# Two-layer trunk with gated-linear and windowed attention, memory cross-attention and MLPs

A Trainium2 kernel in Tile, and a series of changes to it. Each change is traced through the code, then its result is given.

The kernel streams every weight matrix except the small gate matrix `wg` through one list of items. The main loop loads item i + LOAD_AHEAD with a DMA, runs any preparatory sum for item i + PREP_AHEAD, splits item i + SPLIT_AHEAD into a rounded high part and a remainder, and then issues item i's matmuls. ScalarE and VectorE make the splits, TensorE multiplies the high and low parts into PSUM banks of tags main and aux, and generators in `tasks` advance a step at a time for norms and attention. For seven of its eight blocks, the down projection uses a seven-product block scheme whose weight sums are built in place in the sum and b12 tiles. Tile supplies the semaphores and the slots, while the order of the Python calls decides which tile each name means.

## The inputs

The reference program's inputs, by name, type and shape:

~~~text
x: float32 [1, 256, 2048]
mem: float32 [1, 256, 2048]
mem_norm_g: float32 [2048]
attn_norm_g: float32 [2, 2048]
w_in_gla: float32 [1, 2048, 5648]
w_gate_up: float32 [1, 16, 1024]
b_gate: float32 [1, 1024]
gla_out_norm_g: float32 [1, 384]
w_in_swa: float32 [1, 2048, 2432]
sinks: float32 [1, 24]
w_mem_kv: float32 [2, 2048, 1024]
w_out: float32 [2, 2048, 2048]
mlp_norm_g: float32 [2, 2048]
w_up: float32 [2, 2048, 8192]
w_down: float32 [2, 8192, 2048]
final_norm_g: float32 [2048]
~~~

## The kernel

This version passes the check below.

~~~python
from contextlib import ExitStack
import numpy as np
import concourse.bass as bass
import concourse.tile as tile
from concourse import mybir
from concourse.masks import make_identity
from concourse._compat import with_exitstack
F32 = mybir.dt.float32
F32R = mybir.dt.float32r
AF = mybir.ActivationFunctionType
ALU = mybir.AluOpType
AX = mybir.AxisListType.X
P = 128
T = 256
D = 2048
NK = 16
EPS = 1e-5
XSCALE = 128.0 ** -0.5
WIDE = 2048
WR = 3
LOAD_AHEAD = 7
PREP_AHEAD = 3
SPLIT_AHEAD = 2
MEM_AT = (4, 6, 7)
WARM = 14
GLA_ORDER = []
for _h in range(4):
    GLA_ORDER += [("k", _h, 0), ("k", _h, 1), ("q", _h, 0), ("q", _h, 1)]
    if _h:
        GLA_ORDER += [("g", _h - 1, j) for j in range(3)]
GLA_ORDER += [("x", j, 0) for j in range(4)] + [("g", 3, j) for j in range(3)]
def gla_col(job):
    kind, h, j = job
    return {"q": 256 * h + 128 * j, "k": 1024 + 256 * h + 128 * j,
            "g": 3584 + 384 * h + 128 * j, "x": 5136 + 128 * h}[kind]
SWA_COLS = [1536, 1664, 1792] + [1920 + 128 * j for j in range(4)] + [128 * j for j in range(12)]
OUT_ROWS = [[0, 1, 2, 3, 4, 5, 6, 7, 8, 12, 13, 14, 15, 9, 10, 11],
            [12, 13, 14, 15, 0, 1, 2, 3, 4, 5, 6, 7, 8, 9, 10, 11]]
A21, A11, A22, A12, S3, GG, S2, S4 = range(8)
FAST = [(A11, "B11", 0, True, [(0, 0, 1)]),
        (GG, "T1", 1, True, [(1, 1, -1)]),
        (S2, "T2", 0, False, [(0, 1, -1)]),
        (S4, "B22", 1, False, [(0, 1, -1)]),
        (S3, "T3", 0, False, [(1, 1, -1)]),
        (A22, "T4", 0, False, [(1, 0, 1)]),
        (A12, "B21", 1, True, [(0, 0, 1)])]
class Item:
    def __init__(self, src, width, split=None, mm=None, into=None, tile=None, prep=None, use=None,
                 then=None):
        self.src, self.width, self.split, self.mm = src, width, split, mm
        self.into, self.tile, self.prep, self.use, self.then = into, tile, prep, use, then
@with_exitstack
def trunk_kernel(ctx: ExitStack, tc: tile.TileContext, a, out):
    nc = tc.nc
    pe, act, dve, pool_e = nc.tensor, nc.scalar, nc.vector, nc.gpsimd
    cp = ctx.enter_context(tc.tile_pool(name="cp", bufs=1))
    sp = ctx.enter_context(tc.tile_pool(name="sp", bufs=1))
    wp = ctx.enter_context(tc.tile_pool(name="wp", bufs=4))
    tp = ctx.enter_context(tc.tile_pool(name="tp", bufs=3))
    ps = ctx.enter_context(tc.tile_pool(name="ps", bufs=4, space=bass.MemoryType.PSUM))
    def bank(tag, name):
        return ps.tile([P, 512], F32, tag=tag, name=name)
    act.preload_act_table_set("natural_log_exp_and_others")
    def vec(name, shape, queue):
        t = cp.tile(shape, F32, name=name + "_sb")
        queue.dma_start(t, a[name])
        return t
    gains = vec("gains", [P, 5, NK], act)
    G_MEM, G_ATT, G_MLP = 0, 1, 3
    o_gain = vec("o_gain", [P, 3], pool_e)
    sinks = vec("sinks", [P, 24], pool_e)
    ones = cp.tile([P, P], F32, name="ones")
    dve.memset(ones, 1.0)
    shift = cp.tile([P, 1], F32, name="shift")
    dve.memset(shift, float(-22.5 * np.log(2.0)))
    ident = cp.tile([P, P], F32, name="ident")
    make_identity(nc, ident)
    warm = bank("aux", "warm")
    for i in range(WARM):
        pe.matmul(warm[:, 0:P], ones, ones, start=True, stop=True)
    def split_slot(which, name):
        pool = sp if which == "A" else S["phase"].pool
        return [pool.tile([P, 2 * T], F32R, tag=f"{which}{c}", name=f"{name}{c}") for c in range(NK)]
    def split_scaled(dst, src, g):
        act.activation(dst[:, 0:T], src, AF.Copy, scale=g)
        dve.scalar_tensor_tensor(dst[:, T:2 * T], src, g, dst[:, 0:T].bitcast(F32), ALU.mult, ALU.subtract)
    def split_plain(dst, src):
        act.activation(dst[:, 0:T], src, AF.Copy)
        dve.tensor_tensor(dst[:, T:2 * T], src, dst[:, 0:T].bitcast(F32), ALU.subtract)
    class Stats:
        def __init__(self, name):
            self.name = name
            self.ss = cp.tile([P, 2, 4], F32, tag="st_ss", name=name + "_ss", bufs=2)
        def add(self, t, g, src):
            junk = tp.tile([P, 512], F32, tag="junk", name=self.name + "_sq", bufs=1)
            act.activation(junk, src, AF.Square, accum_out=self.ss[:, t, g:g + 1])
        def finish(self, t=slice(0, 2)):
            n = self.name
            v = tp.tile([P, 2], F32, tag="st_v", name=n + "_v", bufs=2)[:, t]
            dve.tensor_reduce(v, self.ss[:, t, :], AX, ALU.add)
            self.tok = inv_sqrt(n, v, 1.0 / D)
            return self.tok
        def spread(self):
            r = cp.tile([P, T], F32, tag="rs", name=self.name + "_rs", bufs=2)
            dve.tensor_copy(r, spread(self.tok, self.name))
            return r
    def spread(tok, name):
        b = bank("aux", name + "_ps")
        for t in range(2):
            w = tp.tile([P, P], F32, tag="st_w", name=f"{name}_w{t}", bufs=2)
            dve.tensor_scalar(w, ones, tok[:, t:t + 1], None, ALU.mult)
            pe.matmul(b[:, t * P:(t + 1) * P], w, ident, start=True, stop=True)
        return b[:, 0:T]
    def inv_sqrt(name, src, scale, r=None, v=None, w=None):
        if r is None:
            k = src.shape[1]
            r = cp.tile([P, 2], F32, tag="is_r", name=name + "_r", bufs=4)[:, 0:k]
            v = tp.tile([P, 2], F32, tag="is_v", name=name + "_v", bufs=2)[:, 0:k]
            w = tp.tile([P, 2], F32, tag="is_w", name=name + "_w", bufs=2)[:, 0:k]
        dve.tensor_scalar(v, src, scale, EPS, ALU.mult, ALU.add)
        act.activation(w, v, AF.Ln, scale=2.0 ** -45)
        act.activation(r, w, AF.Exp, scale=-0.5, bias=shift[:, 0:1])
        dve.scalar_tensor_tensor(w, v, -0.5, r, ALU.mult, ALU.mult)
        dve.tensor_tensor(w, w, r, ALU.mult)
        dve.scalar_tensor_tensor(r, w, 1.5, r, ALU.add, ALU.mult)
        return r
    tasks = []
    def fm_items(name, src, rhs, done, parts=1):
        st = {}
        n = NK // parts
        def part(i):
            def mm(wh, wl):
                if i == 0:
                    st["acc"] = bank("main", name + "_acc")
                acc = st["acc"]
                r = rhs()
                for k in range(n):
                    if k == 8:
                        step_tasks()
                    kk = n * i + k
                    rk = r[kk]
                    pe.matmul(acc, wh[:, k * P:(k + 1) * P], rk, start=kk == 0, stop=False, skip_group_check=True)
                    pe.matmul(acc[:, T:2 * T], wl[:, k * P:(k + 1) * P], rk[:, 0:T], start=False, stop=kk == NK - 1,
                              skip_group_check=True)
                if i == parts - 1:
                    done(acc)
            return Item(src[:, i * n * P:(i + 1) * n * P], n * P, mm=mm)
        return [part(i) for i in range(parts)]
    def tm_items(name, src, n, lhs, done, order=None, parts=(4, 4, 4, 4), tag="main"):
        order = order or list(range(NK))
        st = {}
        def part(c, per):
            def mm(wh, wl):
                if c == 0:
                    st["acc"] = [bank(tag, f"{name}_acc{t}") for t in range(2)]
                r = lhs()
                for t in range(2):
                    if t == 1 and per == 4:
                        step_tasks()
                    for k in range(per):
                        rk = r[order[c + k]]
                        h, l = wh[:, k * n:(k + 1) * n], wl[:, k * n:(k + 1) * n]
                        acc = st["acc"][t][:, 0:n]
                        hi, lo = rk[:, t * P:(t + 1) * P], rk[:, T + t * P:T + (t + 1) * P]
                        pe.matmul(acc, hi, h, start=c + k == 0, stop=False)
                        pe.matmul(acc, hi, l, start=False, stop=False)
                        pe.matmul(acc, lo, h, start=False, stop=c + k == NK - 1)
                if c + per == NK:
                    done(st["acc"])
            return Item(src[c // 4][:, c % 4 * n:(c % 4 + per) * n], per * n, mm=mm)
        return [part(sum(parts[:i]), per) for i, per in enumerate(parts)]
    def combine(acc, name):
        u = S["phase"].pool.tile([P, T], F32, tag="u", name=name + "_u", bufs=2)
        act.activation(u, acc[:, T:2 * T], AF.Copy)
        t = S["phase"].pool.tile([P, T], F32, tag="t", bufs=4, name=name + "_t")
        dve.tensor_tensor(t, acc[:, 0:T], u, ALU.add)
        return t
    S = {}
    def put_out(c, src):
        S["os"][c] = S["phase"].pool.tile([P, 2 * T], F32R, tag=f"B{c}", name=f"os{c}")
        split_plain(S["os"][c], src)
    class Phase:
        def __init__(self, name):
            self.cm = tc.tile_pool(name=name, bufs=1)
            self.pool = self.cm.__enter__()
        def close(self):
            self.cm.__exit__(None, None, None)
    mkv = {}
    dp = ctx.enter_context(tc.tile_pool(name="dp", bufs=1, space=bass.MemoryType.DRAM))
    kept = [dp.tile([P, 1024], F32, name=f"kept_{n}") for n in ("mk", "mv")]
    def new_mkv(layer):
        pool = S["phase"].pool
        mkv[layer] = [pool.tile([P, 4, T], F32, tag="mk", name=f"mk{layer}"),
                      pool.tile([P, 2, 512], F32, tag="mv", name=f"mv{layer}")]
    def flat(layer, i):
        return mkv[layer][i].rearrange("p a b -> p (a b)")
    def keep_mkv():
        for i in range(2):
            act.dma_start(kept[i], flat(1, i))
    def fetch_mkv():
        new_mkv(1)
        for i in range(2):
            act.dma_start(flat(1, i), kept[i])
    def act_item(src, first, n, key, gain, start=None):
        def split(raw):
            if start:
                start()
            for j in range(n):
                c = first + j
                split_scaled(S[key][c], raw[:, j * T:(j + 1) * T], gains[:, gain, c:c + 1])
        if key == "ms":
            return Item(src, n * T, split=split)
        st = []
        def into():
            st.append(S["phase"].pool.tile([P, n * T], F32, tag=f"B{first // 2}", name=f"xraw{first}"))
            return st[0]
        return Item(src, n * T, split=split, into=into, tile=lambda: st[0])
    def mem_items():
        def start():
            S["ms"] = split_slot("B", "ms")
        return [act_item(a["mem"][:, 4 * T * i:4 * T * (i + 1)], 4 * i, 4, "ms", G_MEM, None if i else start)
                for i in range(4)]
    def mem_stat_items():
        def item(t, i):
            def split(raw):
                if t == i == 0:
                    S["mem_st"] = Stats("mem")
                for j in range(2):
                    S["mem_st"].add(t, 2 * i + j, raw[:, j * 512:(j + 1) * 512])
                if t == i == 1:
                    S["mem_st"].finish()
            return Item(a["mem_tok"][t, :, i * 1024:(i + 1) * 1024], 1024, split=split)
        return [item(t, i) for t in range(2) for i in range(2)]
    def x_task():
        for _ in range(2):
            yield
        for t in range(2):
            for g in range(4):
                x[t][g] = cp.tile([P, 512], F32, name=f"x{t}{g}")
                act.dma_start(x[t][g], a["x_tok"][t, :, g * 512:(g + 1) * 512])
                if g % 1 == 1 - 1:
                    yield
        S["st"] = Stats("ax0")
        for t in range(2):
            for g in range(4):
                S["st"].add(t, g, x[t][g])
            yield
        S["st"].finish()
    def mem_halves(layer):
        hs = []
        def mv_done(accs):
            if layer == 1:
                S["mem_r"] = S["mem_st"].spread()
            new_mkv(layer)
            for t in range(2):
                act.activation(mkv[layer][1][:, t, :], accs[t], AF.Copy, scale=S["mem_st"].tok[:, t:t + 1])
        hs += tm_items(f"mv{layer}", a["w_mv"][layer], 512, lambda: S["ms"], mv_done)
        for c in range(4):
            def mk_done(acc, c=c):
                t = combine(acc, f"mk{layer}{c}")
                dve.tensor_tensor(mkv[layer][0][:, c, :], t, S["mem_r"], ALU.mult)
                if (layer, c) == (1, 3):
                    keep_mkv()
            hs += fm_items(f"mk{layer}{c}", a["w_mk"][layer, c], lambda: S["ms"], mk_done)
        return hs
    def xattn_task(layer, h, xq):
        yield
        yield
        pool = S["phase"].pool
        mk, mv = mkv[layer]
        b = bank("aux", f"xs{layer}{h}")
        s3 = b.rearrange("p (t m) -> p t m", t=2)
        for t in range(2):
            pe.matmul(s3[:, t, :], xq[:, t * P:(t + 1) * P], mk[:, h, :], start=True, stop=True)
        nm = pool.tile([P, 2], F32, tag="xnm", name="xnm", bufs=2)
        dve.tensor_reduce(nm, s3, AX, ALU.max)
        dve.tensor_scalar(nm, nm, -XSCALE, None, ALU.mult)
        p = pool.tile([P, 2, T], F32, tag="xp", name="xp", bufs=1)
        d = pool.tile([P, 2], F32, tag="xd", name="xd", bufs=2)
        for t in range(2):
            act.activation(p[:, t, :], s3[:, t, :], AF.Exp, bias=nm[:, t:t + 1], scale=XSCALE, accum_out=d[:, t:t + 1])
        dve.reciprocal(d, d)
        for t in range(2):
            dve.tensor_scalar(p[:, t, :], p[:, t, :], d[:, t:t + 1], None, ALU.mult)
        yield
        yield
        yield
        b = bank("aux", f"xt{layer}{h}")
        for m in range(2):
            for t in range(2):
                pe.transpose(b[:, m * T + t * P:m * T + (t + 1) * P], p[:, t, m * P:(m + 1) * P], ident)
        pt = pool.tile([P, 2, T], F32, tag="xpt", name="xpt", bufs=1)
        act.activation(pt.rearrange("p m t -> p (m t)"), b, AF.Copy)
        yield
        yield
        b = bank("aux", f"xo{layer}{h}")
        for m in range(2):
            pe.matmul(b[:, 0:T], mv[:, m, h * P:(h + 1) * P], pt[:, m, :], start=m == 0, stop=m == 1)
        put_out(12 + h, b[:, 0:T])
    def gla_halves():
        hs = []
        def v_done(g):
            def f(accs):
                if g == 0:
                    S["v"] = S["phase"].pool.tile([P, 2, 1552], F32, name="v")
                for t in range(2):
                    act.activation(S["v"][:, t, g * 388:(g + 1) * 388], accs[t][:, 0:388], AF.Copy,
                                   scale=S["st"].tok[:, t:t + 1])
                if g == 3:
                    tasks.append(gate_task())
            return f
        vs = [tm_items(f"v{g}", a["w_v"][g], 388, lambda: S["xs"], v_done(g), parts=(2, 2, 4, 4, 4) if g < 2 else (4,) * 4)
              for g in range(4)]
        for i, cs in enumerate(((0,), (2,), (4, 6), (8, 10), (12, 14))):
            hs += [act_item(a["x"][:, c * T:(c + 2) * T], c, 2, "xs", G_ATT) for c in cs] + [vs[0][i], vs[1][i]]
        rest = vs[2] + vs[3]
        extra = mem_items() + mem_stat_items()
        for i in range(8):
            hs.append(rest[i])
            if i in MEM_AT:
                hs.append(extra.pop(0))
        def proj_done(job, idx):
            kind, h, j = job
            def f(acc):
                pool = S["phase"].pool
                if idx == 0:
                    S["r"] = S["st"].spread()
                    S["os"] = {}
                t = combine(acc, f"p{idx}")
                if kind == "k":
                    if j == 0:
                        S["kT", h] = pool.tile([P, 2, T], F32, tag="kT", name=f"kT{h}", bufs=2)
                    dve.tensor_tensor(S["kT", h][:, j, :], t, S["r"], ALU.mult)
                elif kind == "q":
                    if j == 0:
                        S["qT", h] = pool.tile([P, 2, T], F32, tag="qT", name=f"qT{h}", bufs=2)
                    dve.scalar_tensor_tensor(S["qT", h][:, j, :], t, 1.0 / 16, S["r"], ALU.mult, ALU.mult)
                    if j == 1:
                        tasks.append(gla_task(h))
                elif kind == "g":
                    sg = S["phase"].pool.tile([P, T], F32, tag="t", bufs=4, name=f"sg{idx}")
                    dve.tensor_tensor(t, t, S["r"], ALU.mult)
                    act.activation(sg, t, AF.Abs)
                    act.activation(sg, sg, AF.Exp, scale=-1.0)
                    act.activation(sg, sg, AF.Ln, bias=1.0)
                    dve.scalar_tensor_tensor(sg, t, 0.0, sg, ALU.min, ALU.subtract)
                    act.activation(sg, sg, AF.Exp)
                    dve.tensor_tensor(sg, t, sg, ALU.mult)
                    dve.scalar_tensor_tensor(sg, S["on", h][:, j, :], o_gain[:, j:j + 1], sg, ALU.mult, ALU.mult)
                    put_out(3 * h + j, sg)
                else:
                    xq = pool.tile([P, T], F32, tag="xq", name=f"xq0{h}", bufs=2)
                    dve.tensor_tensor(xq, t, S["r"], ALU.mult)
                    tasks.append(xattn_task(0, h, xq))
            return f
        for idx, job in enumerate(GLA_ORDER):
            if idx == 4:
                hs += mem_halves(1) + mem_halves(0)
            hs += fm_items(f"p{idx}", a["w_gla"][idx], lambda: S["xs"], proj_done(job, idx))
            for _ in range(2):
                if extra and idx < 4:
                    hs.append(extra.pop(0))
        return hs
    def gate_task():
        yield
        yield
        pool = S["phase"].pool
        glr = pool.tile([17, T], F32, name="glr")
        dve.memset(glr, 1.0)
        b = bank("aux", "glr_ps")
        for t in range(2):
            pe.transpose(b[0:16, t * P:(t + 1) * P], S["v"][:, t, 1536:1552], ident)
        dve.tensor_copy(glr[0:16, :], b[0:16, 0:T])
        S["glr"] = glr
    def gla_task(h):
        pool = S["phase"].pool
        def tmp(name, shape, bufs=1):
            return pool.tile(shape, F32, tag=name, name=f"{name}{h}", bufs=bufs)
        wg = tmp("wg", [17, T], 2)
        pool_e.dma_start(wg, a["wg"][:, h * T:(h + 1) * T])
        b = bank("aux", f"pre{h}")
        for c in range(2):
            pe.matmul(b[:, c * T:(c + 1) * T], wg[:, c * P:(c + 1) * P], S["glr"],
                      start=True, stop=True)
        e = tmp("gl_e", [P, 512])
        act.activation(e, b, AF.Abs)
        act.activation(e, e, AF.Exp, scale=-1.0)
        act.activation(e, e, AF.Ln, bias=1.0)
        dve.scalar_tensor_tensor(e, b, 0.0, e, ALU.min, ALU.subtract)
        cs = tmp("gl_cs", [P, 2, 2, P])
        for s in range(4):
            dve.tensor_tensor_scan(cs[:, s // 2, s % 2, :], ones, e[:, s * P:(s + 1) * P], 0.0, ALU.mult, ALU.add)
        xb = tmp("gl_xb", [P, 2])
        dve.tensor_tensor(xb, cs[:, :, 0, 127], cs[:, :, 0, 63], ALU.subtract)
        dve.tensor_scalar(xb, xb, 1.0 / 16, None, ALU.mult)
        ex = S["phase"].pool.tile([P, 2, P], F32, tag="t", bufs=4, name=f"ex{h}")
        for c in range(2):
            act.activation(ex[:, c, :], cs[:, c, 1, :], AF.Exp, bias=xb[:, c:c + 1], scale=1.0 / 16)
        be = e.rearrange("p (c t i) -> p c t i", c=2, t=2)
        for c in range(2):
            for t in range(2):
                dve.tensor_scalar(be[:, c, t, :], cs[:, c, t, :], cs[:, c, t, 63:64], None, ALU.subtract)
        eq = tmp("gl_eq", [P, 2, T])
        act.activation(eq.rearrange("p c i -> p (c i)"), e, AF.Exp, scale=1.0 / 16)
        act.activation(e, e, AF.Exp, scale=-1.0 / 16)
        qT, kT = S["qT", h], S["kT", h]
        dve.tensor_tensor(kT.rearrange("p c i -> p (c i)"), kT.rearrange("p c i -> p (c i)"), e, ALU.mult)
        dve.tensor_tensor(eq.rearrange("p c i -> p (c i)"), qT.rearrange("p c i -> p (c i)"),
                          eq.rearrange("p c i -> p (c i)"), ALU.mult)
        dve.tensor_tensor(qT[:, :, P:T], qT[:, :, P:T], ex, ALU.mult)
        dve.tensor_copy(qT[:, :, 0:P], eq[:, :, 0:P])
        yield
        yield
        yield
        b = bank("aux", f"ga{h}")
        for c in range(2):
            pe.matmul(b[:, 0:T], kT[:, c, 0:P], qT[:, c, :], start=c == 0, stop=c == 1)
        for c in range(2):
            pe.matmul(b[:, T:T + P], kT[:, c, P:T], eq[:, c, P:T], start=c == 0, stop=c == 1)
        at = tmp("gl_at", [P, 384])
        act.activation(at, b[:, 0:384], AF.Copy)
        for o in (0, T):
            pool_e.affine_select(at[:, o:o + P], at[:, o:o + P], [[1, P]], ALU.is_ge, 0.0, base=0, channel_multiplier=-1)
        yield
        yield
        on = tmp("gl_on", [P, 3, T], 2)
        sq = []
        for j in range(3):
            b = bank("aux", f"go{h}{j}")
            col = h * 384 + j * P
            pe.matmul(b[:, 0:T], S["v"][:, 0, col:col + P], at[:, 0:T], start=True, stop=False, skip_group_check=True)
            pe.matmul(b[:, P:T], S["v"][:, 1, col:col + P], at[:, T:T + P], start=False, stop=True,
                      skip_group_check=True)
            act.activation(on[:, j, :], b[:, 0:T], AF.Copy)
            sq.append(S["phase"].pool.tile([P, T], F32, tag="sq", name=f"gsq{h}{j}", bufs=2))
            act.activation(sq[j], b[:, 0:T], AF.Square)
            if j:
                dve.tensor_tensor(sq[0], sq[0], sq[j], ALU.add)
        yield
        yield
        b = bank("aux", f"gn{h}")
        pe.matmul(b[:, 0:T], ones, sq[0], start=True, stop=True)
        r = tmp("gl_r", [P, T])
        inv_sqrt(f"go{h}", b[:, 0:T], 1.0 / 384, r, *[S["phase"].pool.tile([P, T], F32, tag="t", bufs=4, name=f"go{h}_{z}") for z in "vw"])
        yield
        for j in range(3):
            dve.tensor_tensor(on[:, j, :], on[:, j, :], r, ALU.mult)
        S["on", h] = on
    def start_swa():
        pool = S["phase"].pool
        dist = pool.tile([P, 384], F32, name="dist")
        for o, base in ((0, 0), (P, P), (T, 0)):
            pool_e.iota(dist[:, o:o + P], [[-1, P]], base=base, channel_multiplier=1,
                        allow_small_or_imprecise_dtypes=True)
        big = 3.0e32
        for o in (0, T):
            pool_e.affine_select(dist[:, o:o + P], dist[:, o:o + P], [[-1, P]], ALU.is_ge, big, base=0,
                                 channel_multiplier=1)
        pool_e.affine_select(dist[:, P:T], dist[:, P:T], [[1, P]], ALU.is_gt, big, base=0, channel_multiplier=-1)
        S["dist"] = dist
        S["kd"] = [pool.tile([P, T], F32, name=f"kd{g}") for g in range(3)]
        S["vt"] = pool.tile([P, 2, 256], F32, name="vt")
        S["os"] = {}
        fetch_mkv()
    def kv_task(c, t):
        lo, hi = slice(0, 64), slice(64, P)
        kd = S["kd"]
        if c == 0:
            dve.tensor_copy(kd[0][lo, :], t[lo, :])
            dve.tensor_copy(kd[1][hi, :], t[hi, :])
            act.dma_start(kd[0][hi, :], t[lo, :])
            act.dma_start(kd[1][lo, :], t[hi, :])
        elif c == 1:
            dve.tensor_copy(kd[2][lo, :], t[lo, :])
            act.dma_start(kd[2][hi, :], t[lo, :])
        if c == 0:
            return
        for _ in range(3):
            yield
        b = bank("aux", f"vt{c}")
        for i in range(2):
            pe.transpose(b[:, i * P:(i + 1) * P], t[:, i * P:(i + 1) * P], ident)
        dve.tensor_copy(S["vt"][:, :, (c - 1) * P:c * P], b.rearrange("p (i f) -> p i f", i=4)[:, 0:2, :])
    def swa_task(c, q):
        pool = S["phase"].pool
        yield
        yield
        g = c // 4
        kd, dist = S["kd"][g], S["dist"]
        nm = pool.tile([P, 2, 2], F32, tag="wnm", name="wnm", bufs=3)
        d = pool.tile([P, 2, 2], F32, tag="wd", name="wd", bufs=3)
        es = pool.tile([P, 2, 2], F32, tag="wes", name="wes", bufs=3)
        pp = pool.tile([P, 2, 384], F32, tag="wp", name="wp", bufs=4)
        for i in range(2):
            h = 2 * c + i
            r = slice(64 * i, 64 * i + 64)
            b = bank("aux", f"ws{h}")
            pe.matmul(b[:, 0:P], q[r, 0:P], kd[r, 0:P], start=True, stop=True)
            pe.matmul(b[:, P:384], q[r, P:T], kd[r, :], start=True, stop=True)
            slope = float(np.exp2(np.float32(-8.0 * (h + 1) / 24)))
            dve.scalar_tensor_tensor(pp[:, i, :], dist, -slope, b[:, 0:384], ALU.mult, ALU.add)
        dve.tensor_reduce(nm[:, :, 0], pp[:, :, 0:P], AX, ALU.max)
        dve.tensor_reduce(nm[:, :, 1], pp[:, :, P:384], AX, ALU.max)
        sk = sinks[:, 2 * c:2 * c + 2].unsqueeze(2).to_broadcast([P, 2, 2])
        dve.tensor_tensor(nm, nm, sk, ALU.max)
        dve.tensor_tensor(es, sk, nm, ALU.subtract)
        dve.tensor_scalar(nm, nm, -1.0, None, ALU.mult)
        act.activation(es, es, AF.Exp)
        for i in range(2):
            for t, cols in ((0, slice(0, P)), (1, slice(P, 384))):
                act.activation(pp[:, i, cols], pp[:, i, cols], AF.Exp, bias=nm[:, i, t:t + 1],
                               accum_out=d[:, i, t:t + 1])
        dve.tensor_tensor(d, d, es, ALU.add)
        dve.reciprocal(d, d)
        for i in range(2):
            for t, cols in ((0, slice(0, P)), (1, slice(P, 384))):
                dve.tensor_scalar(pp[:, i, cols], pp[:, i, cols], d[:, i, t:t + 1], None, ALU.mult)
        yield
        yield
        yield
        pt = pool.tile([P, 2, 384], F32, tag="wpt", name="wpt", bufs=3)
        for i in range(2):
            b = bank("aux", f"wt{c}{i}")
            for j in range(3):
                pe.transpose(b[:, j * P:(j + 1) * P], pp[:, i, j * P:(j + 1) * P], ident)
            act.activation(pt[:, i, :], b[:, 0:384], AF.Copy)
        yield
        yield
        b = bank("aux", f"wo{c}")
        vt = S["vt"][:, :, 64 * (g + 1):64 * (g + 2)]
        for i in range(2):
            o = slice(64 * i, 64 * i + 64)
            pe.matmul(b[o, 0:T], vt[:, 0, :], pt[:, i, 0:T], start=True, stop=False, skip_group_check=True)
            pe.matmul(b[o, P:T], vt[:, 1, :], pt[:, i, T:384], start=False, stop=True, skip_group_check=True)
        put_out(c, b[:, 0:T])
    def swa_halves():
        hs = []
        def done(idx):
            def f(acc):
                if idx == 0:
                    S["phase"].close()
                    S["phase"] = Phase("swa")
                pool = S["phase"].pool
                if idx == 0:
                    S["st"].finish()
                    S["r"] = S["st"].spread()
                    start_swa()
                t = combine(acc, f"s{idx}")
                if idx < 3:
                    kv = pool.tile([P, T], F32, tag="kv", name=f"kv{idx}", bufs=3)
                    dve.tensor_tensor(kv, t, S["r"], ALU.mult)
                    tasks.append(kv_task(idx, kv))
                elif idx < 7:
                    q = pool.tile([P, T], F32, tag="xq", name=f"xq1{idx}", bufs=3)
                    dve.tensor_tensor(q, t, S["r"], ALU.mult)
                    tasks.append(xattn_task(1, idx - 3, q))
                else:
                    q = pool.tile([P, T], F32, tag="q", name=f"q{idx}", bufs=4)
                    dve.scalar_tensor_tensor(q, t, 0.125, S["r"], ALU.mult, ALU.mult)
                    tasks.append(swa_task(idx - 7, q))
            return f
        jobs = [fm_items(f"s{idx}", a["w_swa"][idx], lambda: S["xs"], done(idx), 2 if idx < 3 else 1)
                for idx in range(len(SWA_COLS))]
        return [j[0] for j in jobs[0:3]] + [j[1] for j in jobs[0:3]] + [j[0] for j in jobs[3:]]
    def add_residual(g, accs):
        for t in range(2):
            dve.tensor_tensor(x[t][g], accs[t], x[t][g], ALU.add)
    def norm_task(g, name, gain):
        if g == 0:
            S["xs"] = split_slot("A", name)
            S["st"] = Stats(name)
        for t in range(2):
            S["st"].add(t, g, x[t][g])
        yield
        for j in range(0, 4, 2):
            b = bank("aux", f"{name}t{g}{j}")
            for i in range(2):
                for t in range(2):
                    pe.transpose(b[:, i * T + t * P:i * T + (t + 1) * P], x[t][g][:, (j + i) * P:(j + i + 1) * P], ident)
            for i in range(2):
                c = 4 * g + j + i
                split_scaled(S["xs"][c], b[:, i * T:(i + 1) * T], gains[:, gain, c:c + 1])
    def out_halves(layer):
        hs = []
        for g in range(4):
            def done(accs, g=g):
                add_residual(g, accs)
                tasks.append(norm_task(g, f"mx{layer}", G_MLP + layer))
            hs.append(tm_items(f"o{layer}{g}", a["w_out"][layer, g], 512, lambda: S["os"], done, OUT_ROWS[layer]))
        return hs[0][0:3] + hs[1][0:3] + hs[0][3:] + hs[1][3:] + hs[2] + hs[3]
    def mlp_halves(layer):
        unit = {}
        making = {}
        wd = a["w_down"]
        def open_phase():
            S["phase"].close()
            S["phase"] = Phase(f"mlp{layer}")
            S["st"].finish()
        def up(n):
            def done(accs):
                p = S["phase"].pool.tile([P, 2, 512], F32, tag="relu", name=f"p{layer}{n}", bufs=1)
                for t in range(2):
                    act.activation(p[:, t, :], accs[t], AF.Relu, scale=S["st"].tok[:, t:t + 1])
                making[n] = hid_task(n, p)
                tasks.append(making[n])
            its = tm_items(f"u{layer}{n}", a["w_up"][layer, n], 512, lambda: S["xs"], done, tag="main" if n < 2 else "aux")
            if n == 0:
                begin = its[0].mm
                def first_mm(wh, wl):
                    open_phase()
                    begin(wh, wl)
                its[0].mm = first_mm
            return its
        def hid_task(n, p):
            pool = S["phase"].pool
            yield
            yield
            q = pool.tile([P, 8, T], F32, tag="sq", name=f"q{layer}{n}", bufs=1)
            for o in (0, 2):
                b = bank("aux", f"h{layer}{n}{o}")
                for j in range(2):
                    t, half = {A21: (1, 0), A11: (0, 0), A22: (1, 1), A12: (0, 1)}[o + j]
                    for c in range(2):
                        col = (2 * half + c) * P
                        pe.transpose(b[:, j * T + c * P:j * T + (c + 1) * P], p[:, t, col:col + P], ident)
                act.activation(q[:, o:o + 2, :].rearrange("p o c -> p (o c)"), b, AF.Square)
            yield
            yield
            u = pool.tile([P, 7, 512], F32R, tag="hid", name=f"hid{layer}{n}", bufs=3)
            if n // 2 < 7:
                dve.tensor_tensor(q[:, S3:GG + 1, :], q[:, A11:A22 + 1, :], q[:, A21:A21 + 1, :].to_broadcast([P, 2, T]),
                                  ALU.subtract)
                dve.scalar_tensor_tensor(q[:, S2, :], q[:, GG, :], -1.0, q[:, A11, :], ALU.mult, ALU.subtract)
                dve.scalar_tensor_tensor(q[:, S4, :], q[:, S2, :], -1.0, q[:, A12, :], ALU.mult, ALU.subtract)
                first, ops = 1, 7
            else:
                first, ops = 0, 4
            act.activation(u[:, 0:ops, 0:T], q[:, first:first + ops, :], AF.Copy)
            dve.tensor_tensor(u[:, 0:ops, T:2 * T], q[:, first:first + ops, :], u[:, 0:ops, 0:T].bitcast(F32),
                              ALU.subtract)
            unit[n] = u
            del making[n]
        def operand(n, o, c):
            if n in making:
                for _ in making[n]:
                    pass
            if n // 2 < 7:
                o -= 1
            u = unit[n]
            return u[:, o, c * P:(c + 1) * P], u[:, o, T + c * P:T + (c + 1) * P]
        def products(acc, n, o, wh, wl, first, last):
            for c in range(2):
                hi, lo = operand(n, o, c)
                h, l = wh[:, c * 512:(c + 1) * 512], wl[:, c * 512:(c + 1) * 512]
                pe.matmul(acc, hi, h, start=first and c == 0, stop=False, skip_group_check=True)
                pe.matmul(acc, hi, l, start=False, stop=False, skip_group_check=True)
                pe.matmul(acc, lo, h, start=False, stop=last and c == 1, skip_group_check=True)
        sums, held = {}, {}
        def down_fast(e):
            def block(pair, name):
                return wd[layer, e, 2 * pair + int(name[2]) - 1, int(name[1]) - 1]
            def item(idx, pair):
                o, name, which, first, uses = FAST[idx]
                def mm(wh, wl):
                    if pair not in sums:
                        sums[pair] = {}
                    if which not in sums[pair]:
                        sums[pair][which] = bank("main", f"d{layer}{e}{pair}{which}")
                    acc = sums[pair][which]
                    for u in range(2):
                        cols = slice(1024 * u, 1024 * u + 1024)
                        products(acc, 2 * e + u, o, wh[:, cols], wl[:, cols], first and u == 0, u == 1)
                    def take():
                        for t, col, sign in uses:
                            dst = x[t][2 * pair + col]
                            if sign > 0:
                                dve.tensor_tensor(dst, acc, dst, ALU.add)
                            else:
                                dve.tensor_tensor(dst, dst, acc, ALU.subtract)
                    later.append([0, take])
                def tile_of(kind):
                    return lambda: held[kind, pair, e]
                def new(kind):
                    def f():
                        held[kind, pair, e] = S["phase"].pool.tile([P, WIDE], F32, tag=f"{kind}{pair}",
                                                                name=f"{kind}{layer}{e}{pair}")
                        return held[kind, pair, e]
                    return f
                def plus(other):
                    return lambda: pool_e.dma_start(held["sum", pair, e], block(pair, other), accum_op=ALU.add)
                def first_sum():
                    s1 = held["sum", pair, e]
                    dve.tensor_tensor(s1, s1, held["b12", pair, e], ALU.add)
                def third_sum(raw):
                    s3 = held["b12", pair, e]
                    dve.tensor_tensor(s3, s3, raw, ALU.add)
                if name == "B11":
                    return Item(block(pair, "B11"), WIDE, mm=mm, into=new("sum"), tile=tile_of("sum"))
                if name == "T1":
                    return Item(block(pair, "B12"), WIDE, mm=mm, into=new("b12"), tile=tile_of("sum"),
                                prep=first_sum, then=plus("B22"))
                if name == "T2":
                    return Item(None, WIDE, mm=mm, tile=tile_of("sum"), then=plus("B21"))
                if name == "T4":
                    return Item(None, WIDE, mm=mm, tile=tile_of("sum"))
                if name == "T3":
                    return Item(None, WIDE, mm=mm, tile=tile_of("b12"))
                if name == "B22":
                    return Item(block(pair, "B22"), WIDE, mm=mm, use=third_sum)
                return Item(block(pair, name), WIDE, mm=mm)
            return [item(idx, pair) for idx in range(7) for pair in range(2)]
        LAST = [(A11, A21), (A12, A22)]
        def down_plain(g):
            st = {}
            def part(i):
                def mm(wh, wl):
                    if i == 0:
                        if (layer, g) == (1, 0):
                            S["gfin"] = []
                            f = S["phase"].pool.tile([P, WIDE], F32, tag="sum0", name="gfin")
                            act.dma_start(f, a["g_fin"])
                            S["gfin"] = [f[:, z * 512:(z + 1) * 512] for z in range(4)]
                        st["acc"] = [bank("main", f"d{layer}7{g}_acc{t}") for t in range(2)]
                    for t in range(2):
                        if t == 1:
                            step_tasks()
                        for u in range(2):
                            cols = slice(1024 * u, 1024 * u + 1024)
                            products(st["acc"][t], 14 + u, LAST[i][t], wh[:, cols], wl[:, cols], i == u == 0, i == u == 1)
                    if i == 1:
                        add_residual(g, st["acc"])
                        finish(g)
                return Item(wd[layer, 7, g, i], WIDE, mm=mm)
            return [part(i) for i in range(2)]
        def finish(g):
            if layer == 0:
                tasks.append(norm_task(g, "ax1", G_ATT + 1))
            else:
                if g == 0:
                    S["st"] = Stats("fin")
                for t in range(2):
                    S["st"].add(t, g, x[t][g])
                    dve.tensor_tensor(x[t][g], x[t][g], S["gfin"][g], ALU.mult)
        def last_group(hs, at):
            f = [None] * 4
            acc = {}
            def fetch(i):
                def split(raw):
                    f[i] = [[sp.tile([P, 512], F32R, tag=f"A{4 * i + 2 * z + k}", name=f"f{i}{z}{k}") for k in range(2)]
                            for z in range(2)]
                    for k in range(2):
                        r = raw[:, k * 512:(k + 1) * 512]
                        act.activation(f[i][0][k], r, AF.Copy)
                        dve.tensor_tensor(f[i][1][k], r, f[i][0][k].bitcast(F32), ALU.subtract)
                j, u = i // 2, i % 2
                return Item(wd[layer, 7, 3, j][:, 1024 * u:1024 * (u + 1)], 1024, split=split)
            def part(t, i):
                def mm(wh, wl):
                    if i == 0:
                        acc[t] = bank("main", f"last_acc{t}")
                    for c in range(2):
                        hi, lo = operand(14 + i % 2, LAST[i // 2][t], c)
                        h, l = f[i][0][c], f[i][1][c]
                        pe.matmul(acc[t], hi, h, start=i == 0 and c == 0, stop=False)
                        pe.matmul(acc[t], hi, l, start=False, stop=False)
                        pe.matmul(acc[t], lo, h, start=False, stop=i == 3 and c == 1)
                    if i == 3:
                        dve.tensor_tensor(x[t][3], acc[t], x[t][3], ALU.add)
                        S["st"].add(t, 3, x[t][3])
                        final(t)
                return Item(None, 0, mm=mm)
            for i in range(4):
                hs.insert(at + 2 * i, fetch(i))
            hs += [part(t, i) for t in range(2) for i in range(4)]
        def final(t):
            r = S["st"].finish(slice(t, t + 1))
            for g in (0, 2, 1, 3):
                o = x[t][g]
                if g == 3:
                    dve.scalar_tensor_tensor(o, o, r, S["gfin"][3], ALU.mult, ALU.mult)
                elif g == 2:
                    act.activation(o, o, AF.Copy, scale=r)
                else:
                    dve.tensor_scalar(o, o, r, None, ALU.mult)
                nc.sync.dma_start(out[t, :, g * 512:(g + 1) * 512], o)
        def woven(us, ds, tail):
            hs, m = [], len(ds) - tail
            for i, u in enumerate(us):
                hs.append(u)
                hs += ds[m * i // len(us):m * (i + 1) // len(us)]
            return hs + ds[m:]
        first, second = up(0), up(1)
        hs = first[0:3] + second[0:3] + first[3:] + second[3:]
        for e in range(7):
            hs += woven(up(2 * e + 2) + up(2 * e + 3), down_fast(e), 2)
        for g in range(4):
            if (layer, g) == (1, 3):
                last_group(hs, len(hs) - 5)
            else:
                hs += down_plain(g)
        return hs
    S["phase"] = Phase("gla")
    S["xs"] = split_slot("A", "ax0")
    x = [[None] * 4, [None] * 4]
    tasks.append(x_task())
    items = gla_halves() + out_halves(0) + mlp_halves(0) + swa_halves() + out_halves(1) + mlp_halves(1)
    n = len(items)
    raw, hi, lo = {}, {}, {}
    later = []
    def load(i):
        h = items[i]
        if h.src is None:
            return
        if h.into:
            nc.sync.dma_start(h.into(), h.src)
            return
        raw[i] = wp.tile([P, WIDE], F32, tag="wr", name="wr", bufs=WR)
        nc.sync.dma_start(raw[i][:, 0:h.width], h.src)
    def prep(i):
        if items[i].prep:
            items[i].prep()
    def split(i):
        h = items[i]
        if h.src is None and not h.tile:
            return
        w = h.width
        r = h.tile() if h.tile else raw.pop(i)
        if h.split:
            h.split(r)
            return
        full = r[:, 0:w]
        hi[i] = wp.tile([P, WIDE], F32R, tag="wh", name="wh", bufs=3)
        lo[i] = wp.tile([P, WIDE], F32R, tag="wl", name="wl", bufs=3)
        act.activation(hi[i][:, 0:w], full, AF.Copy)
        if h.use:
            h.use(full)
        dve.tensor_tensor(lo[i][:, 0:w], full, hi[i][:, 0:w].bitcast(F32), ALU.subtract)
        if h.then:
            h.then()
    def step_tasks():
        for t in list(tasks):
            try:
                next(t)
            except StopIteration:
                tasks.remove(t)
    def step_later():
        for z in list(later):
            if z[0] == 0:
                later.remove(z)
                z[1]()
            else:
                z[0] -= 1
    for i in range(min(LOAD_AHEAD, n)):
        load(i)
        if i < SPLIT_AHEAD:
            split(i)
    for i in range(n):
        if i + LOAD_AHEAD < n:
            load(i + LOAD_AHEAD)
        if i + PREP_AHEAD < n:
            prep(i + PREP_AHEAD)
        if i + SPLIT_AHEAD < n:
            split(i + SPLIT_AHEAD)
        if items[i].mm:
            step_later()
            step_tasks()
            items[i].mm(hi.pop(i, None), lo.pop(i, None))
    S["phase"].close()
def _prepare(inputs):
    f = {k: np.asarray(v) for k, v in inputs.items()}
    def chunks(v):
        return np.ascontiguousarray(np.moveaxis(v.reshape(v.shape[:-1] + (NK, P)), -1, 0))
    def tokens(v):
        return np.ascontiguousarray(v[0].T.reshape(NK, P, T).transpose(1, 0, 2)).reshape(P, NK * T)
    def fm(w, cols=None):
        w = w.reshape(NK, P, w.shape[1])
        if cols is None:
            cols = range(0, w.shape[2], P)
        w = np.stack([w[:, :, c:c + P] for c in cols])
        return np.ascontiguousarray(w.transpose(0, 2, 1, 3)).reshape(len(w), P, NK * P)
    def tm(w, n, rows=None):
        f = w.shape[1]
        if rows is not None:
            w = w.reshape(NK, P, f)[rows]
        w = w.reshape(-1, 4, P, f // n, n).transpose(3, 0, 2, 1, 4)
        return np.ascontiguousarray(w).reshape(w.shape[0], -1, P, 4 * n)
    def halves(w):
        return tm(w.reshape(2, 2, 256, D).transpose(1, 0, 2, 3).reshape(1024, D), 512)
    gla, swa, mem, down = f["w_in_gla"][0], f["w_in_swa"][0], f["w_mem_kv"], f["w_down"]
    a = {}
    a["x"] = tokens(f["x"])
    a["x_tok"] = f["x"].reshape(2, P, D)
    a["mem"] = tokens(f["mem"])
    a["mem_tok"] = f["mem"].reshape(2, P, D)
    a["g_fin"] = np.ascontiguousarray(np.broadcast_to(f["final_norm_g"], (P, D)))
    a["gains"] = chunks(np.stack([f["mem_norm_g"], f["attn_norm_g"][0], f["attn_norm_g"][1], f["mlp_norm_g"][0],
                                  f["mlp_norm_g"][1]]))
    a["o_gain"] = np.ascontiguousarray(f["gla_out_norm_g"][0].reshape(3, P).T)
    a["sinks"] = np.ascontiguousarray(np.broadcast_to(f["sinks"][0], (P, 24)))
    a["wg"] = np.concatenate([f["w_gate_up"][0], f["b_gate"]], axis=0)
    a["w_v"] = tm(np.concatenate([gla[:, 2048:3584], gla[:, 5120:5136]], axis=1), 388)
    a["w_gla"] = fm(gla, [gla_col(j) for j in GLA_ORDER])
    a["w_swa"] = fm(swa, SWA_COLS)
    a["w_mk"] = np.stack([fm(mem[i, :, 0:512]) for i in range(2)])
    a["w_mv"] = np.stack([tm(mem[i, :, 512:1024], 512)[0] for i in range(2)])
    a["w_out"] = np.stack([tm(f["w_out"][i], 512, OUT_ROWS[i]) for i in range(2)])
    a["w_up"] = np.stack([tm(f["w_up"][i], 512) for i in range(2)])
    a["w_down"] = np.stack([np.stack([halves(down[i, e * 1024:(e + 1) * 1024]) for e in range(8)]) for i in range(2)])
    return a
def _build(a):
    import concourse.bacc as bacc
    nc = bacc.Bacc("TRN2", target_bir_lowering=False, num_devices=1, dynamic_dma_scratch_size=4096)
    arrays, aps = {}, {}
    for name, v in a.items():
        arrays[f"in_{name}_dram"] = v
        aps[name] = nc.dram_tensor(f"in_{name}_dram", v.shape, F32, kind="ExternalInput").ap()
    out = nc.dram_tensor("out_0_dram", (2, P, D), F32, kind="ExternalOutput").ap()
    with tile.TileContext(nc) as tc:
        trunk_kernel(tc, aps, out)
    return nc, arrays
def kernel(**inputs):
    from concourse.bass_utils import run_bass_kernel_spmd
    nc, arrays = _build(_prepare(inputs))
    r = run_bass_kernel_spmd(nc, [arrays], core_ids=[0])
    o = r.results[0]["out_0_dram"]
    return np.asarray(o).reshape(1, T, D)
~~~

## The check

Each version is built for the chip and then run in the instruction-level simulator with its race detector on. The run must end, and the outputs must be finite and agree with the reference within bounds. A version can fail by a data race (a PSUM bank conflict among them), a semaphore race, a deadlock, NaN or inf, wrong values, a read of memory that it has not written, or a refusal by the build. The simulator fills memory that was never written with NaN and refuses most reads of bytes that still belong to an earlier tile. Tile gives a tile its slot at its first write; tiles of one tag take their slots in the order in which the code first writes them, while other ready work may be reordered; a deadlock over slots is found when the kernel is built.

## Change 1, to the kernel above

~~~diff
--- before.py
+++ after.py
@@ -717,7 +717,7 @@
                     if i == 0:
                         if (layer, g) == (1, 0):
                             S["gfin"] = []
-                            f = S["phase"].pool.tile([P, WIDE], F32, tag="sum0", name="gfin")
+                            f = S["phase"].pool.tile([P, WIDE], F32R, tag="sum0", name="gfin").bitcast(F32)
                             act.dma_start(f, a["g_fin"])
                             S["gfin"] = [f[:, z * 512:(z + 1) * 512] for z in range(4)]
                         st["acc"] = [bank("main", f"d{layer}7{g}_acc{t}") for t in range(2)]
@@ -800,6 +800,7 @@
                 hs += down_plain(g)
         return hs
     S["phase"] = Phase("gla")
+    mkv[0] = [S["phase"].pool.tile([P, 4, T], F32, name="mk0"), S["phase"].pool.tile([P, 2, 512], F32, name="mv0")]
     S["xs"] = split_slot("A", "ax0")
     x = [[None] * 4, [None] * 4]
     tasks.append(x_task())
~~~

The change allocates gfin as an F32R tile under tag sum0 and uses it through an F32 bitcast, and it adds an early mkv[0] assignment with two tiles named mk0 and mv0 in the gla pool. Two things are to be checked: whether the gla pool with these two tiles fits in SBUF, and whether gfin's bitcast view covers the bytes that finish and final read.

The pools opened before the phase take 72 KiB per partition in wp (`wr`, `wh` and `wl`, three 8 KiB slots each), 32 KiB in sp, 3.2 KiB in tp and 19.7 KiB in cp, 16 KiB of that for the x tiles. The sum is 126.8 KiB. The Trainium skill's page on SBUF gives 224 KiB per partition, so 97.2 KiB remain before `dynamic_dma_scratch_size=4096` is taken off.

In gla the B tags take 32 KiB, `v` 12.1, `mk` with `mv` 8, `kT` with `qT` 8, `gl_on` 6, `t` 4, nine tags of 2 KiB make 18, and the others 3.7: 91.8 KiB. The new tiles carry no `tag="mk"` or `tag="mv"`, so they get slots of their own, 4 KiB each, although `new_mkv(0)` replaces the list before any use. The pool then asks for 99.8 KiB and cannot be placed.

F32R and F32 elements are both 4 bytes, so the bitcast gfin keeps its 2048 columns. `finish` reads slices 0 to 2 and `final` slice 3, all written by the DMA. The build stops at the pool.

Verdict: the build refuses it.

Result: the version was refused by the build.

~~~text
ValueError: Not enough space for pool "gla" with 99.78125 kb per partition, max_allocated=0 in MemoryType.SB. There was 93 kb per partition left
  Pool allocated at kernel.py:185
  line 924, in kernel: nc, arrays = _build(_prepare(inputs))
  line 920, in _build: trunk_kernel(tc, aps, out)
~~~

## Change 2, to the kernel above

~~~diff
--- before.py
+++ after.py
@@ -208,13 +208,7 @@
             for j in range(n):
                 c = first + j
                 split_scaled(S[key][c], raw[:, j * T:(j + 1) * T], gains[:, gain, c:c + 1])
-        if key == "ms":
-            return Item(src, n * T, split=split)
-        st = []
-        def into():
-            st.append(S["phase"].pool.tile([P, n * T], F32, tag=f"B{first // 2}", name=f"xraw{first}"))
-            return st[0]
-        return Item(src, n * T, split=split, into=into, tile=lambda: st[0])
+        return Item(src, n * T, split=split)
     def mem_items():
         def start():
             S["ms"] = split_slot("B", "ms")
~~~

The change loads the x chunks into the shared wr tiles instead of xraw tiles under the B tags. Two things are to be checked: whether every wr load, issued LOAD_AHEAD items early into WR slots, waits only on splits that do not need a later load, and whether each S["xs"] chunk is written by split_scaled before the first w_v product that reads it.

Every gla item now takes a `wr` tile. `load(j)` is issued at iteration j-7 and, with `WR = 3`, takes the slot of item j-3, which `split(j-3)` frees at iteration j-5. That split needs its own load and, for a weight, one of three `wh` and `wl` slots, held by a weight numbered j-6 or lower whose products were issued by iteration j-6. Those products read xs or ms chunks of still lower items. Every wait points to a lower item, so a load held on `nc.sync` delays only loads that nothing before it needs.

The parts `(2, 2, 4, 4, 4)` cover chunks 0-1, 2-3, 4-7, 8-11 and 12-15. The x items for `(0,)`, `(2,)`, `(4, 6)`, `(8, 10)` and `(12, 14)` write two chunks each and stand before the part that reads them. An x item a is split by iteration a-2 or before the loop, and its readers have higher indices, so `split_scaled` precedes each matmul in the code and Tile orders the read after the write. The split reads columns 0 to 511, exactly the `h.width` that was loaded.

Verdict: it passes the check.

Result: the version passed the check.

## Change 3, to the kernel above

~~~diff
--- before.py
+++ after.py
@@ -679,20 +679,20 @@
                                 dve.tensor_tensor(dst, dst, acc, ALU.subtract)
                     later.append([0, take])
                 def tile_of(kind):
-                    return lambda: held[kind, pair, e]
+                    return lambda: held[kind, pair]
                 def new(kind):
                     def f():
-                        held[kind, pair, e] = S["phase"].pool.tile([P, WIDE], F32, tag=f"{kind}{pair}",
+                        held[kind, pair] = S["phase"].pool.tile([P, WIDE], F32, tag=f"{kind}{pair}",
                                                                 name=f"{kind}{layer}{e}{pair}")
-                        return held[kind, pair, e]
+                        return held[kind, pair]
                     return f
                 def plus(other):
-                    return lambda: pool_e.dma_start(held["sum", pair, e], block(pair, other), accum_op=ALU.add)
+                    return lambda: pool_e.dma_start(held["sum", pair], block(pair, other), accum_op=ALU.add)
                 def first_sum():
-                    s1 = held["sum", pair, e]
-                    dve.tensor_tensor(s1, s1, held["b12", pair, e], ALU.add)
+                    s1 = held["sum", pair]
+                    dve.tensor_tensor(s1, s1, held["b12", pair], ALU.add)
                 def third_sum(raw):
-                    s3 = held["b12", pair, e]
+                    s3 = held["b12", pair]
                     dve.tensor_tensor(s3, s3, raw, ALU.add)
                 if name == "B11":
                     return Item(block(pair, "B11"), WIDE, mm=mm, into=new("sum"), tile=tile_of("sum"))
~~~

The change drops e from the keys of held, so successive values of e share one entry per kind and pair. Two things are to be checked: whether held["b12", pair] names the current e's tile when third_sum and T3's split use it, and whether held["sum", pair] still names the current e's tile when T4's split reads it, given the next B11 load at LOAD_AHEAD.

`woven` makes blocks of 22 items. Counted from 0, pair 0 has T1 at 4, B22 at 11, T3 at 14 and T4 at 18; pair 1 has them at 6, 13, 16 and 19. Iteration i runs `load(i + LOAD_AHEAD)`, then the prep, then `split(i + SPLIT_AHEAD)`. `held["b12", pair]` is rebound when the next e's T1, items 26 and 28, are loaded, at iterations 19 and 21. `third_sum` runs at 9 and 11 and T3's split at 12 and 14, so both see the current e's tile.

The next e's B11 for pair 0 is item 23, and `new("sum")` rebinds `held["sum", 0]` at iteration 23-7 = 16. T4 of pair 0 is split at iteration 18-2 = 16, after the load in the loop body. `tile_of` looks the key up at that moment and returns the tile of e+1, which holds only that e's B11.

For e from 0 to 5, in both layers, A22 is multiplied by the wrong matrix and added into `x[1][0]`. Pair 1 escapes: item 25 loads at 18, after its T4 split at 17. Tile orders the load before the read, so nothing races and the values are wrong.

Verdict: it gives wrong values.

Result: the version gave wrong values.

~~~text
output 0 (1, 256, 2048): relative error 5.165e-01 (under 2e-2 is asked for); farthest at (0, 141, 446): -87.6196060180664 for 46.108760833740234
~~~

## Change 4, to the kernel above

~~~diff
--- before.py
+++ after.py
@@ -18,8 +18,8 @@
 XSCALE = 128.0 ** -0.5
 WIDE = 2048
 WR = 3
-LOAD_AHEAD = 7
-PREP_AHEAD = 3
+LOAD_AHEAD = 5
+PREP_AHEAD = 4
 SPLIT_AHEAD = 2
 MEM_AT = (4, 6, 7)
 WARM = 14
@@ -679,20 +679,20 @@
                                 dve.tensor_tensor(dst, dst, acc, ALU.subtract)
                     later.append([0, take])
                 def tile_of(kind):
-                    return lambda: held[kind, pair, e]
+                    return lambda: held[kind, pair]
                 def new(kind):
                     def f():
-                        held[kind, pair, e] = S["phase"].pool.tile([P, WIDE], F32, tag=f"{kind}{pair}",
+                        held[kind, pair] = S["phase"].pool.tile([P, WIDE], F32, tag=f"{kind}{pair}",
                                                                 name=f"{kind}{layer}{e}{pair}")
-                        return held[kind, pair, e]
+                        return held[kind, pair]
                     return f
                 def plus(other):
-                    return lambda: pool_e.dma_start(held["sum", pair, e], block(pair, other), accum_op=ALU.add)
+                    return lambda: pool_e.dma_start(held["sum", pair], block(pair, other), accum_op=ALU.add)
                 def first_sum():
-                    s1 = held["sum", pair, e]
-                    dve.tensor_tensor(s1, s1, held["b12", pair, e], ALU.add)
+                    s1 = held["sum", pair]
+                    dve.tensor_tensor(s1, s1, held["b12", pair], ALU.add)
                 def third_sum(raw):
-                    s3 = held["b12", pair, e]
+                    s3 = held["b12", pair]
                     dve.tensor_tensor(s3, s3, raw, ALU.add)
                 if name == "B11":
                     return Item(block(pair, "B11"), WIDE, mm=mm, into=new("sum"), tile=tile_of("sum"))
~~~

The change sets LOAD_AHEAD to 5 and PREP_AHEAD to 4 and drops e from the keys of held. Two things are to be checked: whether T4's split looks up held["sum", pair] before the next e's B11 load rebinds it, and whether B11's split reads held["sum", pair] before first_sum adds B12 into it, for both pairs.

Each `woven` block has 22 items. Counted from its first, T4 stands at 18 for pair 0 and 19 for pair 1, and the next e's B11 at 23 and 25. A split comes two iterations before its item, so the T4 lookups of `held["sum", pair]` run at iterations 16 and 17. With `LOAD_AHEAD = 5` the rebinding loads run at 18 and 20. T4 therefore names the current e's tile for both pairs.

B11 stands at 1 and 3 and T1 at 4 and 6, three items later in either pair. For a B11 at position p, its split runs at iteration p-2. T1's prep, with `PREP_AHEAD = 4`, runs at p+3-4 = p-1, one iteration later. `first_sum` thus adds B12 after B11's split has been issued, and Tile holds the in-place write until those reads are done.

The b12 key is safe as well. T1's load is at p+3-5 = p-2, before the prep at p-1. The next T1 loads, items 26 and 28, come at 21 and 23, after T3's splits at 12 and 14.

Verdict: it passes the check.

Result: the version passed the check.

## Change 5, on top of change 4

~~~diff
--- before.py
+++ after.py
@@ -146,29 +146,31 @@
                     done(acc)
             return Item(src[:, i * n * P:(i + 1) * n * P], n * P, mm=mm)
         return [part(i) for i in range(parts)]
-    def tm_items(name, src, n, lhs, done, order=None, parts=(4, 4, 4, 4), tag="main"):
+    def tm_items(name, src, n, lhs, done, order=None, per=4, tag="main"):
         order = order or list(range(NK))
         st = {}
-        def part(c, per):
+        def part(i):
             def mm(wh, wl):
-                if c == 0:
+                if i == 0:
                     st["acc"] = [bank(tag, f"{name}_acc{t}") for t in range(2)]
                 r = lhs()
                 for t in range(2):
                     if t == 1 and per == 4:
                         step_tasks()
                     for k in range(per):
-                        rk = r[order[c + k]]
+                        kk = per * i + k
+                        rk = r[order[kk]]
                         h, l = wh[:, k * n:(k + 1) * n], wl[:, k * n:(k + 1) * n]
                         acc = st["acc"][t][:, 0:n]
                         hi, lo = rk[:, t * P:(t + 1) * P], rk[:, T + t * P:T + (t + 1) * P]
-                        pe.matmul(acc, hi, h, start=c + k == 0, stop=False)
+                        pe.matmul(acc, hi, h, start=kk == 0, stop=False)
                         pe.matmul(acc, hi, l, start=False, stop=False)
-                        pe.matmul(acc, lo, h, start=False, stop=c + k == NK - 1)
-                if c + per == NK:
+                        pe.matmul(acc, lo, h, start=False, stop=kk == NK - 1)
+                if per * (i + 1) == NK:
                     done(st["acc"])
+            c = per * i
             return Item(src[c // 4][:, c % 4 * n:(c % 4 + per) * n], per * n, mm=mm)
-        return [part(sum(parts[:i]), per) for i, per in enumerate(parts)]
+        return [part(i) for i in range(NK // per)]
     def combine(acc, name):
         u = S["phase"].pool.tile([P, T], F32, tag="u", name=name + "_u", bufs=2)
         act.activation(u, acc[:, T:2 * T], AF.Copy)
@@ -208,13 +210,7 @@
             for j in range(n):
                 c = first + j
                 split_scaled(S[key][c], raw[:, j * T:(j + 1) * T], gains[:, gain, c:c + 1])
-        if key == "ms":
-            return Item(src, n * T, split=split)
-        st = []
-        def into():
-            st.append(S["phase"].pool.tile([P, n * T], F32, tag=f"B{first // 2}", name=f"xraw{first}"))
-            return st[0]
-        return Item(src, n * T, split=split, into=into, tile=lambda: st[0])
+        return Item(src, n * T, split=split)
     def mem_items():
         def start():
             S["ms"] = split_slot("B", "ms")
@@ -232,7 +228,7 @@
             return Item(a["mem_tok"][t, :, i * 1024:(i + 1) * 1024], 1024, split=split)
         return [item(t, i) for t in range(2) for i in range(2)]
     def x_task():
-        for _ in range(2):
+        for _ in range(4):
             yield
         for t in range(2):
             for g in range(4):
@@ -309,10 +305,15 @@
                 if g == 3:
                     tasks.append(gate_task())
             return f
-        vs = [tm_items(f"v{g}", a["w_v"][g], 388, lambda: S["xs"], v_done(g), parts=(2, 2, 4, 4, 4) if g < 2 else (4,) * 4)
-              for g in range(4)]
-        for i, cs in enumerate(((0,), (2,), (4, 6), (8, 10), (12, 14))):
-            hs += [act_item(a["x"][:, c * T:(c + 2) * T], c, 2, "xs", G_ATT) for c in cs] + [vs[0][i], vs[1][i]]
+        vs = [tm_items(f"v{g}", a["w_v"][g], 388, lambda: S["xs"], v_done(g), per=2 if g < 2 else 4) for g in range(4)]
+        for i in range(8):
+            if i == 0:
+                hs.append(act_item(a["x"][:, 0:2 * T], 0, 2, "xs", G_ATT))
+            elif i == 1:
+                hs.append(act_item(a["x"][:, 2 * T:4 * T], 2, 2, "xs", G_ATT))
+            elif i % 2 == 0:
+                hs.append(act_item(a["x"][:, 2 * i * T:(2 * i + 4) * T], 2 * i, 4, "xs", G_ATT))
+            hs += [vs[0][i], vs[1][i]]
         rest = vs[2] + vs[3]
         extra = mem_items() + mem_stat_items()
         for i in range(8):
~~~

The change gives tm_items a uniform per, cuts the first two w_v groups into eight parts, loads x through wr in two- and four-chunk items, and makes x_task yield four times first. Two things are to be checked: whether x_task reaches S["st"].finish() before v_done reads S["st"].tok, and whether each S["xs"] chunk is split before the part that multiplies it.

`x_task` pauses four times, then issues one x_tok load per step in steps 5 to 12, adds the squares of t = 0 in step 13 and of t = 1 in step 14, and calls `S["st"].finish()` in step 15. `step_tasks()` runs once before each item that has an `mm`; parts with `per` 2 add no middle step and x items have no `mm`. The parts of v0 and v1 alternate, so v0's eighth part is the 15th such item. Its step runs `finish`, which sets `tok`, and only then does its `mm` call `v_done(0)`. v1 follows at step 16.

Part i reads chunks 2i and 2i+1. The x items stand before parts 0, 1, 2, 4 and 6 and write chunks 0-1, 2-3, 4-7, 8-11 and 12-15, so each chunk's writer has a lower index than every part reading it. A split is issued two items ahead, before those products, and Tile orders the reads after it. Four chunks fill 1024 columns of a 2048-column `wr` tile, all loaded.

Verdict: it passes the check.

Result: the version passed the check.

## Change 6, to the kernel above

~~~diff
--- before.py
+++ after.py
@@ -18,8 +18,8 @@
 XSCALE = 128.0 ** -0.5
 WIDE = 2048
 WR = 3
-LOAD_AHEAD = 7
-PREP_AHEAD = 3
+LOAD_AHEAD = 5
+PREP_AHEAD = 4
 SPLIT_AHEAD = 2
 MEM_AT = (4, 6, 7)
 WARM = 14
~~~

The change lowers LOAD_AHEAD from 7 to 5 and raises PREP_AHEAD from 3 to 4. Two things are to be checked: whether the load of B12 into held["b12", pair, e] is issued before first_sum reads that tile, and whether B11's split reads held["sum", pair, e] before first_sum changes it, for both pairs in the order that woven gives.

`woven` spreads twelve of the fourteen products among eight up parts and puts the last two behind them, which places B11 at block positions 1 and 3 and T1 at 4 and 6. Take a block starting at item s. With `LOAD_AHEAD = 5`, T1's load, which brings B12 into `held["b12", pair, e]`, is issued at iterations s-1 and s+1. With `PREP_AHEAD = 4`, `first_sum` runs at s and s+2. The load comes first in either pair, and Tile makes the add wait for the DMA. B11's own loads, at s-4 and s-2, have made the sum entries.

B11's split runs two items ahead, at s-1 and s+1, one iteration before the `first_sum` of its pair. Its copy and subtract read the plain B11, and the in-place add is ordered after those reads.

The first block starts 8 items into `mlp_halves`, so its B11 is item 9 and loads at item 4, after `first_mm` opened the phase at item 0. The x items with `into` load five ahead and split two ahead, so `st[0]` exists when it is read.

Verdict: it passes the check.

Result: the version passed the check.
